# A change to a kernel

A Trainium2 kernel in raw Bass. Each change is traced through the code before it is run; then its result is given, and at the end why.

## The inputs

From the reference program:

~~~python
D_MODEL = 1024
BATCH = 1
SEQ = 1024
DEPTH = 1
HEAD_DIM = 64
N_HEADS_DIL = 8
N_HEADS_SB = 8
DIL_WIDTH = N_HEADS_DIL * HEAD_DIM
SB_WIDTH = N_HEADS_SB * HEAD_DIM
DIL_PATTERNS = ((128, 1), (512, 4), (2048, 16))
BLOCK = 128
ROPE_THETA = 500000.0
ROPE_DIM = HEAD_DIM // 4
N_MEM = 256
N_HEADS_MEM = 4
MEM_HEAD_DIM = 128
MEM_WIDTH = N_HEADS_MEM * MEM_HEAD_DIM
D_FF = -(-(8 * D_MODEL) // (3 * 256)) * 256
IN_COLS = 3 * DIL_WIDTH + 3 * SB_WIDTH + 2 * D_MODEL
RMS_EPS = 1e-6
MAX_POS_OFFSET = 1024
kernel_name = "hybrid_dilated_stickbreak_gated_block"
_drawn_inputs = setup_inputs
def setup_inputs(seed: int = 0) -> dict:
    key = jax.random.key(seed)
    ks = jax.random.split(key, 20)
    def w(k, shape):
        return jax.random.normal(k, shape, jnp.float32) * (shape[-2] ** -0.5)
    def gain(k, shape):
        return 1.0 + 0.01 * jax.random.normal(k, shape, jnp.float32)
    x = jax.random.normal(ks[0], (BATCH, SEQ, D_MODEL), jnp.float32)
    mem = jax.random.normal(ks[1], (BATCH, N_MEM, D_MODEL), jnp.float32)
    offs = jax.random.randint(ks[2], (BATCH, 1), 0, MAX_POS_OFFSET, dtype=jnp.int32)
    positions = offs + jnp.arange(SEQ, dtype=jnp.int32)[None, :]
    return {
        "x": x,
        "mem": mem,
        "positions": positions,
        "g_mix": gain(ks[3], (DEPTH, D_MODEL)),
        "w_in": w(ks[4], (DEPTH, D_MODEL, IN_COLS)),
        "w_up_a": w(ks[5], (DEPTH, DIL_WIDTH, D_MODEL)),
        "w_up_b": w(ks[6], (DEPTH, SB_WIDTH, D_MODEL)),
        "w_out": w(ks[7], (DEPTH, D_MODEL, D_MODEL)),
        "g_mem_q": gain(ks[8], (DEPTH, D_MODEL)),
        "g_mem_kv": gain(ks[9], (DEPTH, D_MODEL)),
        "w_q_mem": w(ks[10], (DEPTH, D_MODEL, MEM_WIDTH)),
        "w_kv_mem": w(ks[11], (DEPTH, D_MODEL, 2 * MEM_WIDTH)),
        "w_o_mem": w(ks[12], (DEPTH, MEM_WIDTH, D_MODEL)),
        "g_ffn": gain(ks[13], (DEPTH, D_MODEL)),
        "w_ffn_gate": w(ks[14], (DEPTH, D_MODEL, D_FF)),
        "w_ffn_up": w(ks[15], (DEPTH, D_MODEL, D_FF)),
        "w_ffn_down": w(ks[16], (DEPTH, D_FF, D_MODEL)),
        "g_final": gain(ks[17], (D_MODEL,)),
    }
def setup_inputs(seed=0):
    import zlib
    import numpy as np
    out = dict(_drawn_inputs(seed))
    spreads = {}
    factors = {'g_mix': 8.0, 'g_mem_q': 8.0, 'g_mem_kv': 8.0, 'g_ffn': 7.79, 'g_final': 5.751}
    for name, (base, spread) in spreads.items():
        noise = np.random.default_rng([zlib.crc32(name.encode()), seed]).standard_normal(out[name].shape)
        drawn = base * np.exp(spread * noise) if base else spread * noise
        out[name] = __import__('jax').numpy.asarray(drawn.astype(out[name].dtype))
    for name, factor in factors.items():
        out[name] = (out[name] * factor).astype(out[name].dtype)
    return out
~~~

## The kernel

This version passes the check below. Parts that the changes do not touch are left out, as marked.

~~~python
from contextlib import ExitStack
import concourse.bass as bass
from concourse import mybir
ALU = mybir.AluOpType
ACT = mybir.ActivationFunctionType
F32 = mybir.dt.float32
F32R = mybir.dt.float32r
I32 = mybir.dt.int32
AX_X = mybir.AxisListType.X
P = 128
T = 1024
D = 1024
KT = D // P
HALF = 512
NB = T // P
HD = 64
PAIRS = 4
NM = 256
# ... lines 19 to 31 left out
N_CHUNKS = len(CHUNKS)
N_A = N_CHUNKS // 2
LAG = 3
SLOTS = N_CHUNKS + LAG + 1
QUERIES = 2 * NB
def width(s):
    return CHUNKS[s][3] * P
def opens(s):
    _, b, c, n = CHUNKS[s]
    return c + n == b + 1
def closes(s):
    return 0 <= s < N_CHUNKS and CHUNKS[s][2] == 0
def query(s):
    return sum(closes(r) for r in range(s))
def siblings(s):
    return [s] if opens(s) else [s - 1, s]
class Plan:
    def __init__(self, names, passes, transposes):
        self.names = names
        self.units = {n: 2 * k for k, n in enumerate(names)}
        self.tile = {n: k for k, n in enumerate(names)}
        self.fill = [[] for _ in range(SLOTS)]
        self.end = {}
        self.turned = {}
        todo = [(n, half, p) for n in names for half in range(2) for p in range(3)]
        assert len(passes) == SLOTS and sum(passes) == len(todo)
        for s in range(SLOTS):
            for _ in range(passes[s]):
                n, half, p = todo.pop(0)
                self.fill[s].append((n, half, p))
# ... lines 62 to 68 stand in the diff
            self.after[engine][slot].append(what)
        for n in names:
            s = self.end[(n, 1)]
            if n in ("KB", "QB"):
                then("act", s + 2, "hi", n)
                then("dve", s + 3, "lo", n)
# ... lines 75 to 92 stand in the diff
SPLIT_NUMBER = {"KB": 3, "QB": 4, "QA": 5, "KA": 6, "TB": 3, "TA": 5}
HEAD_TILES = 3
HEAD_UNITS = 2 * HEAD_TILES
def blk(n, size=P):
    return slice(n * size, (n + 1) * size)
def build(nc, xT, memT, positions, gains, weights, ident_d, rope_d, bias_d, mask_d, outT):
    with ExitStack() as ctx:
        gates_d = nc.dram_tensor("gates_scratch", [2 * KT, P, T], F32, kind="Internal").ap()
        kv_d = nc.dram_tensor("memory_kv_scratch", [4, P, T], F32, kind="Internal").ap()
        o_d = nc.dram_tensor("o_scratch", [KT, P, T], F32, kind="Internal").ap()
# ... lines 103 to 109 left out
        n_hi = keep("n_hi", [P, KT, T], F32R)
        n_lo = keep("n_lo", [P, KT, T], F32R)
        rms = keep("rms", [P, T], F32)
        ident = keep("ident", [P, P], F32)
# ... lines 114 to 118 left out
        def phase(*tensors):
            with ExitStack() as p:
                return [p.enter_context(nc.sbuf_tensor(n, s, d)) for n, s, d in tensors]
        (x_f, sq0, pos_i, ang, rnd, mem_f, mem_r, mg_hi, mg_lo, mem_sq, k_f) = phase(
            ("x_f", [P, KT, T], F32), ("sq0", [P, 2, T], F32), ("pos_i", [P, T], I32), ("ang", [P, T], F32),
            ("rnd", [P, 2, T], F32), ("mem_f", [P, KT, NM], F32), ("mem_r", [P, NM], F32),
            ("mg_hi", [P, KT, NM], F32R), ("mg_lo", [P, KT, NM], F32R), ("mem_sq", [P, KT, NM], F32),
            ("k_f", [P, NM], F32))
        (_, vm_out, _, km_out) = phase(
            ("pad_x", [P, KT // 2, T], F32), ("vm_out", [P, 2, 2, MH * P], F32R),
# ... lines 129 to 142 stand in the diff
        (m_hi, m_lo, _, g_a, g_b, y_a, y_b) = phase(
            ("m_hi", [P, KT, T], F32R), ("m_lo", [P, KT, T], F32R), ("pad_g", [P, EARLY_H, T], F32),
            ("g_a", [P, 2, T], F32), ("g_b", [P, 2, T], F32),
            ("y_a", [P, 4, HALF], F32), ("y_b", [P, 2, HALF], F32))
        (_, h, sq, q_t) = phase(
            ("pad_m", [P, 2 * KT, T], F32), ("h", [P, KT, T], F32), ("sq", [P, T], F32), ("q_t", [P, T], F32))
        (qm_hi, qm_lo, km, vm, p_m, pm_hi, pm_lo) = phase(
            ("qm_hi", [P, MH, T], F32R), ("qm_lo", [P, MH, T], F32R),
            ("km", [P, 2, MH, NM], F32R), ("vm", [P, 2, 2, MH * P], F32R),
            ("p_m", [P, 3, 2, NM], F32), ("pm_hi", [P, 2, 2, 2 * P], F32R), ("pm_lo", [P, 2, 2, 2 * P], F32R))
        (a_hi, a_lo, g_f, u_f) = phase(
            ("a_hi", [P, 2, T], F32R), ("a_lo", [P, 2, T], F32R),
# ... lines 155 to 161 stand in the diff
        w_rounded, w_split, w_begun = sem("w_rounded"), sem("w_split"), sem("w_begun")
        bank_full, bank_free = sem("bank_full"), sem("bank_free")
        act_step, dve_step = sem("act_step"), sem("dve_step")
        squared, summed, mean_full, rms_raw, rms_ready = (
            sem("squared"), sem("summed"), sem("mean_full"), sem("rms_raw"), sem("rms_ready"))
        nhi_ready, nlo_ready = sem("nhi_ready"), sem("nlo_ready")
        ang_ready, sin_ready = sem("ang_ready"), sem("sin_ready")
        swap_in, rope_done = [sem("swap_q"), sem("swap_k")], sem("rope_done")
        qk_hi_s, qk_lo_s = sem("qk_hi"), sem("qk_lo")
        vt_full, vt_hi_s, vt_lo_s = sem("vt_full"), sem("vt_hi"), sem("vt_lo")
# ... lines 172 to 174 left out
        mask_ready, soft_ready, arg_ready = sem("mask_ready"), sem("soft_ready"), sem("arg_ready")
        pt_full, pt_hi_s, pt_lo_s, av_full = sem("pt_full"), sem("pt_hi_s"), sem("pt_lo_s"), sem("av_full")
        o_low_s, o_sum_s, o_out = sem("o_low_s"), sem("o_sum_s"), [sem(f"o_out{n}") for n in range(2)]
# ... lines 178 to 193 left out
        B_ROUND = B_MIX + HEAD_UNITS
        BANKS_ROUND = 2 * len(ROUND.names)
# ... lines 196 to 223 left out
        def _(sp):
# ... lines 225 to 232 left out
            sp.dma_start(ident[:], ident_d).then_inc(ident_in, 16)
            sp.dma_start(bias_A[:], bias_d).then_inc(bias_in, 16)
            sp.dma_start(mask_B[:], mask_d).then_inc(bias_in, 16)
# ... lines 236 to 241 left out
        def _(pool):
            def split(b, loaded, tile_free, number):
# ... lines 244 to 247 left out
                for part in range(2):
                    at = blk(part, HALF)
                    ins = pool.tensor_scalar(w_hi[:, b, at], stage[:, b, at], 1.0, 1.0, ALU.mult, ALU.mult)
                ins.then_inc(w_rounded, 1)
                pool.wait_ge(w_rounded, number)
                for part in range(4):
                    at = blk(part, 2 * P)
                    ins = pool.tensor_tensor(w_lo[:, b, at], stage[:, b, at], w_hi[:, b, at].bitcast(F32), ALU.subtract)
# ... lines 256 to 261 left out
            for c in range(2 * KT):
# ... lines 263 to 265 left out
                pool.tensor_tensor(part, part, sq[:, blk(c % 2, HALF)], ALU.add).then_inc(summed, 1)
        @block.tensor
        def _(pe):
            def passes(bank, units, mv_hi, mv_lo, which, ks, first, last, wait=None):
# ... lines 270 to 285 left out
            def begin_tile(number):
                pe.wait_ge(w_split, number)
            def product(bank, b, half, which=(0, 1, 2), hi=None, lo=None, wait=None):
                hi, lo = hi or n_hi, lo or n_lo
# ... lines 290 to 292 left out
            def mean(number, halves=range(2)):
                pe.wait_ge(summed, number)
# ... lines 295 to 340 left out
            def unit_pass(tile_number, buffer, half, p, banks_read):
                if p == 0:
                    if half == 0:
                        begin_tile(tile_number)
                    pe.wait_ge(bank_free, banks_read)
                lead, last = product(ps[:, half, :], buffer, half, (p,))
                if p == 0 and half == 0:
# ... lines 348 to 356 stand in the diff
                bank = i * BANKS_ROUND + B_ROUND
                def logits(s):
                    m, qb, c, _ = CHUNKS[s]
                    at = slice(c * P, c * P + width(s))
                    q_hi, q_lo, k_hi, k_lo = qk[m]
                    if s == 0:
# ... lines 363 to 369 stand in the diff
                    for n, (a, b) in enumerate(((q_hi, k_hi), (q_hi, k_lo), (q_lo, k_hi))):
                        for h in range(2):
                            hs = slice(h * HD, (h + 1) * HD)
                            ins = pe.matmul(ps[:, 2 + h, 0:width(s)], a[hs, blk(qb)], b[hs, at],
                                            start=(n == 0), stop=(n == 2 and not diagonal))
                    if diagonal:
                        for h in range(2):
                            ins = pe.matmul(ps[:, 2 + h, width(s) - P:width(s)], ident_r[:], mask_r[:],
                                            start=False, stop=True)
                    ins.then_inc(logits_full, 1)
                def transposes(s):
                    pe.wait_ge(p_ready, base + (s + 1))
                    if s:
                        pe.wait_ge(pt_lo_s, base + s)
                    for h in range(2):
                        for n in range(CHUNKS[s][3]):
                            ins = pe.transpose(ps_t[:, h, n, :], rows[:, s % 4, h, blk(n)], ident[:])
# ... lines 387 to 408 stand in the diff
                    if s < N_CHUNKS:
                        logits(s)
                    if 0 <= s - LAG - 1 < N_CHUNKS:
                        attend(s - LAG - 1)
                    if 0 <= s - LAG < N_CHUNKS:
# ... lines 414 to 422 stand in the diff
                            unit_pass(i * TILES_IN + (tile + 1), tile % 2, half, p, bank + (unit - 1))
            for tile in range(3):
                for half in range(2):
                    for p in range(3):
                        unit_pass(W_MIX + tile + 1, tile % 2, half, p, B_MIX + max(0, 2 * tile + half - 1))
            pe.wait_ge(kv_lo_s, 2 * MH)
            for half in range(2):
# ... lines 430 to 436 stand in the diff
            pe.wait_ge(o_lo_s, KT // 2)
            pe.wait_ge(bank_free, B_GATED)
            with pe.Fori(0, KT // 2) as i:
                for b in range(2):
                    begin_tile(i * 2 + (W_GATED + b + 1))
                    for c in range(4):
# ... lines 443 to 446 left out
                        pe.wait_ge(bank_free, i * 8 + (B_GATED + n - 3))
                        lead, last = passes(
                            ps[:, n % 4, :], lambda k: (b, k * P), lambda k: n_hi[:, k, blk(half, HALF)],
                            lambda k: n_lo[:, k, blk(half, HALF)], (0, 1, 2), range(4 * m, 4 * m + 4), True, True)
# ... lines 451 to 453 left out
            with pe.Fori(0, KT // 2) as i:
                for b in range(2):
                    begin_tile(i * 2 + (W_OUT + b + 1))
                    for half in range(2):
                        n = 2 * b + half
                        pe.wait_ge(bank_free, i * 4 + (B_OUT + n - 3))
# ... lines 460 to 468 left out
            def q_pass(t, half, which, wait=None):
                p = which[0]
                if p == 0:
                    if half == 0:
                        begin_tile(W_QM + t + 1)
                    pe.wait_ge(bank_free, B_QM + 2 * t + half - (1 if t else 3))
# ... lines 475 to 483 left out
            pe.wait_ge(bank_free, B_QM)
# ... lines 485 to 523 left out
            pe.wait_ge(bank_free, B_OM)
            pe.wait_ge(om_lo, MU)
            with pe.Fori(0, KT // 4) as i:
                for b in range(2):
                    begin_tile(i * 2 + (W_OM + b + 1))
                    for c in range(4):
                        n = 4 * b + c
                        pe.wait_ge(bank_free, i * 8 + (B_OM + n - 3))
# ... lines 532 to 538 left out
            def wide(b, start, ring_at, wait=None):
                for half in range(2):
                    pe.wait_ge(bank_free, start + (half - 3))
# ... lines 542 to 548 left out
            def down(tile, buffer, start, ring_at):
                for n in range(KT):
# ... lines 551 to 553 left out
                    for half in range(2):
                        c = 2 * n + half
                        pe.wait_ge(bank_free, start + (c - 3))
# ... lines 557 to 586 left out
            for c in range(4):
                pe.wait_ge(bank_free, B_END + c - 3)
# ... lines 589 to 592 left out
            for c in range(2 * KT):
                if c < 4:
                    _, last = last_down(c, (1,), True)
                else:
                    if c == 4:
                        begin_tile(W_END + 2)
                    pe.wait_ge(bank_free, B_END + c - 3)
# ... lines 600 to 607 left out
        def _(act):
# ... lines 609 to 617 left out
            def factors(number):
                if number == 1:
                    act.wait_ge(bank_free, B_MIX)
                else:
                    act.wait_ge(rms_raw, number - 1)
                step(act.activation(rms[:], rms[:], ACT.Ln))
                act.activation(rms[:], rms[:], ACT.Exp, scale=-0.5).then_inc(rms_ready, 1)
            def kv_hi(t):
                if t < MH:
                    act.wait_ge(k_f_ready, t + 1)
                    act.activation(km_out[:, 0, t, :], k_f[:], ACT.Copy).then_inc(kv_hi_s, 1)
                else:
# ... lines 630 to 632 left out
                    act.activation(vm_out[:, 0, mt, blk(pair, NM)], ps[:, 2 + t % 6, 0:NM], ACT.Copy,
                                   scale=r_col[:, mt:mt + 1]).then_inc(kv_hi_s, 1)
# ... lines 635 to 640 left out
            for k in range(KT):
# ... lines 642 to 647 left out
                if k == 3:
                    act.wait_ge(mrms_raw, 1)
                    step(act.activation(mem_r[:], mem_r[:], ACT.Ln))
                    act.activation(mem_r[:], mem_r[:], ACT.Exp, scale=-0.5).then_inc(mrms, 1)
                if k in KEYS_AT:
                    kv_hi(KEYS_AT.index(k))
# ... lines 654 to 666 left out
                act.dma_start(kv_d[2 + a], vm_out[:, a, :, :].rearrange("p m n -> p (m n)").bitcast(F32)).then_inc(kv_out, 16)
            act.wait_ge(kv_out, 64)
            def swap_dma(n, src):
                for head in (0, HD):
                    for to, of in ((0, 8), (8, 0)):
                        act.dma_start(swap[head + to:head + to + 8, :], raw[head + of:head + of + 8, src, :]
                                      ).then_inc(swap_in[n], 16)
# ... lines 674 to 692 stand in the diff
                def row_of(s):
                    return rows[:, s % 4, :, 0:width(s)]
                def exponentials(s):
                    act.wait_ge(max_ready, i * NB + (query(s) + 1))
                    for kind, r in enumerate(siblings(s)):
                        for h in range(2):
                            row, c = rows[:, r % 4, h, 0:width(r)], query(s) % 2 * 2 + h
                            ins = act.activation(row, row, ACT.Exp, scale=HD ** -0.5, bias=stat[:, 1, c:c + 1],
                                                 accum_out=stat[:, 2 + kind, c:c + 1])
                    ins.then_inc(exp_ready, 1)
                def normalise(s):
                    act.wait_ge(inv_ready, i * NB + (query(s) + 1))
                    for r in siblings(s):
                        for h in range(2):
                            row, c = rows[:, r % 4, h, 0:width(r)], query(s) % 2 * 2 + h
                            ins = act.activation(row, row, ACT.Copy, scale=stat[:, 5, c:c + 1])
                        ins.then_inc(p_ready, 1)
                def scaled(s):
                    act.wait_ge(logits_full, base + (s + 1))
                    act.activation(row_of(s), ps[:, 2:4, 0:width(s)], ACT.Copy, scale=HD ** -0.5).then_inc(logits_free, 1)
                def softplus_rest(s):
                    e = e_row[:, s % 2, :, 0:width(s)]
                    n = i * (2 * N_A) + (STEPS_ACT + 2 * (s - N_A))
# ... lines 716 to 718 left out
                    act.activation(e, e, ACT.Exp, scale=-1.0).then_inc(act_step, 1)
                    act.wait_ge(act_step, n + 2)
                    act.activation(e, e, ACT.Ln, bias=1.0).then_inc(soft_ready, 1)
                def weights_of(s):
                    act.wait_ge(arg_ready, i * N_A + (s - N_A + 1))
                    act.activation(row_of(s), row_of(s), ACT.Exp).then_inc(p_ready, 1)
                for s in range(SLOTS + 2):
                    if N_A <= s < N_CHUNKS:
                        scaled(s)
                    u = s - LAG
                    if 0 <= u < N_CHUNKS:
                        n = CHUNKS[u][3]
                        act.wait_ge(pt_full, base + (u + 1))
                        act.activation(pt[:, :, 0:n, 0, :], ps_t[:, :, 0:n, :], ACT.Copy).then_inc(pt_hi_s, 1)
# ... lines 733 to 746 stand in the diff
                        softplus_rest(s)
                    for what, name, *rest in plan.after["act"][s]:
                        unit = plan.units.get(name)
                        if what == "swap":
                            act.wait_ge(bank_free, bank + (unit + 2))
                            if name == "KA":
                                act.wait_ge(rope_done, i * 2 + 3)
                            swap_dma(RAW[name], RAW[name])
                        elif what == "hi":
                            if name[1] == "A":
                                act.wait_ge(rope_done, i * 2 + (3 + RAW[name]))
                            else:
                                act.wait_ge(bank_free, bank + (unit + 2))
                            round_hi(name)
                        elif what == "store":
                            m = int(name[1])
                            act.wait_ge(bank_free, bank + (unit + 2))
                            act.dma_start(gates_d[bass.ds(i * 4 + m, 1), :, :].rearrange("o p n -> p (o n)"),
                                          raw[:, RAW[name], :]).then_inc(gate_out[m % 2], 16)
                    u = s - LAG - 2
                    if closes(u):
                        store_o(i, u)
                    if plan is LAST and s in LOAD_O:
                        act.wait_ge(bank_full, B_GATED)
                        for b in range(2):
                            act.wait_ge(o_out[b], 16 + 16 * (QUERIES // 2 * i + QUERIES // 4))
                        for k in LOAD_O[s]:
                            act.dma_start(n_lo[:, k, :].bitcast(F32), o_d[k]).then_inc(tile_in[k], 16)
                    if plan is LAST and s in ROUND_O:
                        round_o(ROUND_O[s])
            def round_o(k):
                act.wait_ge(tile_in[k], 32)
                act.activation(n_hi[:, k, :], n_lo[:, k, :].bitcast(F32), ACT.Copy).then_inc(o_hi_s, 1)
            def store_o(i, s):
                m, qb, _, _ = CHUNKS[s]
                u = query(s)
                act.wait_ge(o_sum_s, i * QUERIES + (u + 1))
                dst = o_d[bass.ds(i + 4 * "AB".index(m), 1), :, blk(qb)].rearrange("o (h d) q -> d (o h) q", h=2)
                act.dma_start(dst, o_sum[:, u % 2, :, :]).then_inc(o_out[u % 2], 16)
            STEPS_ACT = steps[0]
            act.wait_ge(bias_in, 32)
# ... lines 788 to 793 stand in the diff
            steps[0] += PAIRS * 2 * N_A
            def load_gates(j, b):
                for g, at in ((g_a, 0), (g_b, KT)):
                    act.dma_start(g[:, b, :], gates_d[bass.ds(j + at, 1), :, :].rearrange("o p n -> p (o n)")
                                  ).then_inc(g_in[b], 16)
            for b in range(2):
                act.wait_ge(o_out[b], PAIRS * QUERIES // 2 * 16 + 16)
# ... lines 801 to 810 left out
            def gated(i, more):
                for b in range(2):
# ... lines 813 to 815 left out
                    for half in range(2):
                        act.wait_ge(y_ready, i * 4 + (2 * b + half + 1))
                        apart(act)
                        act.activation(m_hi[:, bass.ds(i * 2 + b, 1), blk(half, HALF)].rearrange("p o n -> p (o n)"),
                                       y_a[:, 2 * b + half, :], ACT.Copy).then_inc(m_hi_s, 1)
# ... lines 821 to 830 left out
            def next_operand(j, number, g, banks):
                act.wait_ge(bank_free, banks)
# ... lines 833 to 836 left out
                act.activation(nj, hj, ACT.Copy, scale=gj).then_inc(nhi_ready, 1)
                act.wait_ge(summed, number + (KT + 1))
# ... lines 839 to 848 left out
            def q_round(t):
                act.wait_ge(bank_free, B_QM + 2 * t + 2)
                act.activation(qm_hi[:, t, :], q_t[:], ACT.Copy).then_inc(qm_hi_s, 1)
            q_round(0)
            for s in range(MU + 4):
                if s < MU:
                    act.wait_ge(mx_ready, s + 1)
                    for j in range(2):
                        c = 2 * (s % 2) + j
                        ins = act.activation(p_m[:, s % 3, j, :], ps[:, 2 + s % 2, blk(j, NM)], ACT.Exp,
                                             scale=P ** -0.5, bias=stat[:, 1, c:c + 1], accum_out=stat[:, 2, c:c + 1])
# ... lines 860 to 868 left out
                if 0 <= u < MU:
                    hd, qp = divmod(u, HU)
                    act.wait_ge(mav_full, u + 1)
                    act.activation(qm_hi[:, hd, blk(qp, 2 * P)], ps[:, 6 + u % 2, 0:2 * P], ACT.Copy).then_inc(om_hi, 1)
# ... lines 873 to 879 left out
            def hidden(f, gate_out_of_psum, number):
                act.wait_ge(bank_free, gate_out_of_psum)
                act.activation(g_f[:, f, :], g_f[:, f, :], ACT.Silu).then_inc(silu_ready, 1)
                act.wait_ge(hidden_ready, number)
                act.activation(a_hi[:, f, :], u_f[:, f, :], ACT.Copy).then_inc(a_hi_s, 1)
# ... lines 885 to 890 left out
            def last_factors(half):
# ... lines 892 to 894 left out
                act.activation(part, part, ACT.Exp, scale=-0.5).then_inc(rms_ready, 1)
            def store(half, k):
                act.wait_ge(out_ready, half * KT + k + 1)
                act.dma_start(outT[k][:, blk(half, HALF)], h[:, k, blk(half, HALF)]).then_inc(out_done, 16)
            for c in range(2 * KT):
                half, j = divmod(c, KT)
                act.wait_ge(bank_free, B_END + c + 1)
                if c >= 2:
                    act.wait_ge(summed, 3 * KT + c)
                act.activation(sq[:, blk(c % 2, HALF)], h[:, j, blk(half, HALF)], ACT.Square).then_inc(squared, 1)
# ... lines 905 to 913 left out
        def _(dve):
# ... lines 915 to 921 left out
            def raw_factors(number):
                dve.wait_ge(mean_full, 2 * number - 2)
                dve.tensor_scalar(rms[:], flat(ps[:, 6:8, :]), EPS, None, ALU.add).then_inc(rms_raw, 1)
# ... lines 925 to 928 left out
            for k in range(KT):
                dve.wait_ge(mg_hi_s, k + 1)
                dve.scalar_tensor_tensor(mg_lo[:, k, :], mem_f[:, k, :], gain[:, G_MEMKV + k:G_MEMKV + k + 1],
                                         mg_hi[:, k, :].bitcast(F32), ALU.mult, ALU.subtract).then_inc(mg_lo_s, 1)
# ... lines 933 to 942 left out
            def kv_lo(t):
                bank = ps[:, 2 + t % 6, 0:NM]
                if t < MH:
# ... lines 946 to 950 left out
                    dve.tensor_tensor(k_f[:], bank, mem_r[:], ALU.mult).then_inc(k_f_ready, 1)
# ... lines 952 to 961 left out
            for k in range(KT):
                dve.wait_ge(nhi_ready, k + 1)
                dve.scalar_tensor_tensor(n_lo[:, k, :], x_f[:, k, :], gain[:, G_MIX + k:G_MIX + k + 1],
                                         n_hi[:, k, :].bitcast(F32), ALU.mult, ALU.subtract).then_inc(nlo_ready, 1)
# ... lines 966 to 968 left out
                dve.tensor_tensor(rms[:], rms[:], sq0[:, k % 2, :], ALU.add).then_inc(summed, 1)
                if k == 2:
                    dve.wait_ge(mmean, 1)
                    dve.tensor_scalar(mem_r[:], ps[:, 7, 0:NM], EPS, None, ALU.add).then_inc(mrms_raw, 1)
# ... lines 973 to 982 left out
            dve.tensor_scalar(rnd[:, 1, :], rnd[:, 1, :], -1.0, pi / 2, ALU.mult, ALU.add).then_inc(ang_ready, 1)
# ... lines 984 to 986 left out
            for half in range(2):
                dve.tensor_scalar(rms[:, blk(half, HALF)], ps[:, half, :], EPS, None, ALU.add).then_inc(bank_free, 1)
            dve.wait_ge(sin_ready, 2)
            step(dve.memset(swap[:], 0.0))
            for b in range(2):
                dve.memset(o_sum[:, b, :, :], 0.0).then_inc(o_out[b], 16)
            for b in range(2):
                dve.memset(raw[:, b, 0:1], 0.0).then_inc(gate_out[b], 16)
# ... lines 995 to 997 left out
            def read_out(name, half, bank_unit):
                dve.wait_ge(bank_full, bank_unit + 1)
                dve.tensor_tensor(raw[:, RAW[name], blk(half, HALF)], ps[:, half, :], rms[:, blk(half, HALF)],
                                  ALU.mult).then_inc(bank_free, 1)
            def lo_part(name, number, filled):
                dst, hi = qk[name[1]][1 if name[0] == "Q" else 3], qk[name[1]][0 if name[0] == "Q" else 2]
                dve.wait_ge(bank_free, filled)
                dve.wait_ge(qk_hi_s, number)
                dve.tensor_tensor(dst[:], raw[:, RAW[name], :], hi[:].bitcast(F32), ALU.subtract).then_inc(qk_lo_s, 1)
            def rope(src, swapped, follow, parts=range(3)):
                x = raw[:, src, :]
                if 0 in parts:
                    dve.wait_ge(swap_in[src], swapped)
                    follow(dve.tensor_tensor(swap[:], swap[:], sin_t[:], ALU.mult))
                if 1 in parts:
# ... lines 1013 to 1025 stand in the diff
            rope(0, 64, step)
            read_out("KA", 1, B_MIX + 3)
            lo_part("QA", 1, B_MIX + 2)
            read_out("VA", 0, B_MIX + 4)
            rope(1, 64, step)
# ... lines 1031 to 1037 stand in the diff
                                  ALU.subtract).then_inc(o_lo_s, 1)
            def round_(i, plan, links):
                base = i * N_CHUNKS
                bank = i * BANKS_ROUND + B_ROUND
                local = [0]
                def link(ins):
                    local[0] += 1
                    ins.then_inc(dve_step, 1)
                    dve.wait_ge(dve_step, i * LINKS + (steps[0] + local[0]))
                def biased(s):
                    _, qb, c, _ = CHUNKS[s]
                    at = T - (qb + 1) * P + c * P
                    dve.wait_ge(logits_full, base + (s + 1))
                    if not opens(s):
                        dve.wait_ge(logits_free, base + s)
                    for h in range(2):
                        u = query(s) % 2 * 2 + h
                        top = stat[:, 0, u:u + 1]
                        apart(dve)
                        ins = dve.tensor_tensor_reduce(
                            out=rows[:, s % 4, h, 0:width(s)], in0=ps[:, 2 + h, 0:width(s)],
                            in1=bias_A[:, at:at + width(s)], scale=1.0,
                            scalar=NEG_MAX if opens(s) else top, op0=ALU.add, op1=ALU.max, accum_out=top)
                    ins.then_inc(logits_free, 1)
                    if closes(s):
# ... lines 1063 to 1066 left out
                def inverses(s):
                    u = query(s) % 2 * 2
                    dve.wait_ge(exp_ready, i * NB + (query(s) + 1))
# ... lines 1070 to 1074 left out
                def remaining(s):
                    w = width(s)
                    row, e = rows[:, s % 4, :, 0:w], e_row[:, s % 2, :, 0:w]
                    dve.wait_ge(soft_ready, i * N_A + (s - N_A + 1))
# ... lines 1079 to 1083 left out
                    link(ins)
                    if not closes(s):
                        link(dve.tensor_copy(stat[:, 6, 0:2], e[:, :, 0]))
                def argument(s):
                    w = width(s)
                    row = rows[:, s % 4, :, 0:w]
                    dve.tensor_tensor(row, row, e_row[:, s % 2, :, 0:w], ALU.subtract).then_inc(arg_ready, 1)
                for s in range(SLOTS + 2):
                    if s < N_A:
                        biased(s)
                    if N_A <= s - 1 < N_CHUNKS:
                        remaining(s - 1)
                    u = s - LAG
                    if 0 <= u < N_CHUNKS:
                        n = CHUNKS[u][3]
                        dve.wait_ge(pt_hi_s, base + (u + 1))
                        dve.tensor_tensor(pt[:, :, 0:n, 1, :], ps_t[:, :, 0:n, :], pt[:, :, 0:n, 0, :].bitcast(F32),
                                          ALU.subtract).then_inc(pt_lo_s, 1)
                    if N_A <= s - 1 < N_CHUNKS:
                        argument(s - 1)
                    if closes(s - 1) and s - 1 < N_A:
                        inverses(s - 1)
                    u = s - LAG - 1
                    if closes(u):
# ... lines 1108 to 1119 stand in the diff
                            rope(RAW[name], i * 64 + 128, link, rest)
                        elif what == "lo":
                            lo_part(name, i * 4 + SPLIT_NUMBER[name], bank + (unit + 2))
                        elif what == "read":
                            split = {"KB": 1, "QB": 2, "QA": 3, "KA": 4, "G0": 5 if plan is ROUND else 3,
                                     "G1": 6 if plan is ROUND else 4}.get(name)
                            stored = {"KB": 1, "QB": 1, "G2": 2, "G3": 2}.get(name)
# ... lines 1127 to 1130 left out
                            read_out(name, rest[0], bank + (unit + rest[0]))
                    if plan is LAST and s - 1 in ROUND_O:
                        o_rest(ROUND_O[s - 1])
                assert local[0] == links
            LINKS = 4 + 2 * N_A + 4 + QUERIES + 4
            dve.wait_ge(bias_in, 32)
            with dve.Fori(0, PAIRS - 1) as i:
                round_(i, ROUND, LINKS)
            round_(PAIRS - 1, LAST, LINKS - 4)
# ... lines 1140 to 1144 left out
            with dve.Fori(0, KT // 2) as i:
                for b in range(2):
                    j = i * 2 + b
                    dve.wait_ge(g_ready, i * 4 + (2 * b + 2))
                    for c in range(4):
# ... lines 1150 to 1153 left out
                        dve.tensor_tensor((ya, yb)[m], ps[:, n % 4, :], (g_a, g_b)[m][:, b, blk(half, HALF)], ALU.mult
                                          ).then_inc(bank_free, 1)
                        if m == 0:
                            continue
                        dve.wait_ge(bank_free, i * 8 + (B_GATED + n + 1))
                        dve.tensor_tensor(ya, ya, yb, ALU.add).then_inc(y_ready, 1)
                        dve.wait_ge(m_hi_s, i * 4 + (2 * b + half + 1))
                        hi = flat(m_hi[:, bass.ds(j, 1), blk(half, HALF)])
                        lo = flat(m_lo[:, bass.ds(j, 1), blk(half, HALF)])
                        dve.tensor_tensor(lo, ya, hi.bitcast(F32), ALU.subtract).then_inc(m_lo_s, 1)
            def add_product(j, bank, start):
                for half in range(2):
# ... lines 1166 to 1168 left out
                    dve.tensor_tensor(hj, ps[:, bank + half, :], hj, ALU.add).then_inc(bank_free, 1)
            def next_operand(j, number, g, start):
                dve.wait_ge(bank_free, start + 2)
                dve.wait_ge(nhi_ready, number + (KT + 1))
                gj = gain[:, bass.ds(j + g, 1)]
                dve.scalar_tensor_tensor(column(n_lo, j), column(h, j), gj, column(n_hi, j).bitcast(F32),
                                         ALU.mult, ALU.subtract).then_inc(nlo_ready, 1)
                dve.wait_ge(squared, number + (KT + 1))
                dve.wait_ge(summed, number + (KT + 1))
                dve.tensor_tensor(rms[:], rms[:], sq[:], ALU.add).then_inc(summed, 1)
# ... lines 1179 to 1194 left out
            def q_read(t, half):
# ... lines 1196 to 1199 left out
                dve.tensor_tensor(q_t[:, blk(half, HALF)], ps[:, half, :], rms[:, blk(half, HALF)], ALU.mult
                                  ).then_inc(bank_free, 1)
            def q_split(t):
                dve.wait_ge(bank_free, B_QM + 2 * t + 2)
                dve.wait_ge(qm_hi_s, t + 1)
                dve.tensor_tensor(qm_lo[:, t, :], q_t[:], qm_hi[:, t, :].bitcast(F32), ALU.subtract).then_inc(qm_lo_s, 1)
# ... lines 1206 to 1208 left out
            for s in range(MU + 4):
# ... lines 1210 to 1228 left out
                if 0 <= u < MU:
                    dve.wait_ge(mt_hi, u + 1)
                    dve.tensor_tensor(pm_lo[:, u % 2, :, :], ps[:, 4 + u % 2, :].rearrange("p (m n) -> p m n", m=2),
                                      pm_hi[:, u % 2, :, :].bitcast(F32), ALU.subtract).then_inc(mt_lo, 1)
                u = s - 3
                if 0 <= u < MU:
                    hd, qp = divmod(u, HU)
                    dve.wait_ge(om_hi, u + 1)
                    dve.tensor_tensor(qm_lo[:, hd, blk(qp, 2 * P)], ps[:, 6 + u % 2, 0:2 * P],
                                      qm_hi[:, hd, blk(qp, 2 * P)].bitcast(F32), ALU.subtract).then_inc(om_lo, 1)
# ... lines 1239 to 1250 left out
            def half_out(dst, unit, bank):
                for half in range(2):
                    dve.wait_ge(bank_full, unit + (half + 1))
                    dve.tensor_tensor(dst[:, blk(half, HALF)], ps[:, bank + half, :], rms[:, blk(half, HALF)],
                                      ALU.mult).then_inc(bank_free, 1)
            def hidden(f, unit, bank, number):
                half_out(u_f[:, f, :], unit, bank)
                dve.wait_ge(bank_free, unit + 2)
                dve.wait_ge(silu_ready, number)
                dve.tensor_tensor(u_f[:, f, :], u_f[:, f, :], g_f[:, f, :], ALU.mult).then_inc(hidden_ready, 1)
                dve.wait_ge(a_hi_s, number)
# ... lines 1262 to 1275 left out
            def last_add(c):
# ... lines 1277 to 1279 left out
                dve.tensor_tensor(hj, ps[:, c % 4, :], hj, ALU.add).then_inc(bank_free, 1)
            def last_raw(half):
                dve.wait_ge(mean_full, 5 + half)
                dve.tensor_scalar(rms[:, blk(half, HALF)], ps[:, 6 + half, :], EPS, None, ALU.add).then_inc(rms_raw, 1)
# ... lines 1284 to 1299 left out
def weight_stream(np, w_in, w_up_a, w_up_b, w_out, w_q_mem, w_kv_mem, w_o_mem, w_ffn_gate, w_ffn_up, w_ffn_down):
# ... lines 1301 to 1320 left out
    def down(pair):
        rows = w_ffn_down[pair * 2 * P:(pair + 1) * 2 * P]
# ... lines 1323 to 1328 left out
def constants(np):
    ident = np.eye(P, dtype=np.float32)
# ... lines 1331 to 1342 left out
def kernel(**inputs):
# ... lines 1344 to 1349 left out
    ident, rope, bias, mask = constants(np)
# ... lines 1351 to 1366 left out
~~~

## The check

Each version is built for the chip and then run in the instruction-level simulator with its race detector on. The run must end, and the outputs must be finite and agree with the reference within bounds. A version can fail by a data race, a semaphore race, a deadlock, NaN or inf, wrong values, a read of memory that it has not written, or a refusal by the build. The simulator fills memory that was never written with NaN and refuses most reads of bytes that still belong to an earlier tile.

## Change 1, to the kernel above

~~~diff
--- before.py
+++ after.py
@@ -62,7 +62,7 @@
                 self.end[(n, half)] = s
             for n, at in transposes.items():
                 if s in at:
-                    self.fill[s].insert(1, (n, at.index(s), None))
+                    self.fill[s].insert(0, (n, at.index(s), None))
                     self.turned[s] = (n, at.index(s))
         self.after = {"dve": [[] for _ in range(SLOTS + 2)], "act": [[] for _ in range(SLOTS + 2)]}
         def then(engine, slot, *what):
@@ -75,18 +75,19 @@
             elif n in ("QA", "KA"):
                 then("act", s + 2, "swap", n)
                 then("dve", s + 3, "rope", n, 0, 1, 2)
-                then("act", s + 4, "hi", n)
-                then("dve", s + 5, "lo", n)
+                free = N_A + (n == "KA") + 1
+                then("act", max(s + 4, free), "hi", n)
+                then("dve", max(s + 5, free + 1), "lo", n)
             elif n[0] == "G":
                 then("act", min(s + 2, SLOTS), "store", n)
         for (n, half), s in self.end.items():
             then("dve", s + 1, "read", n, half)
         for work in self.after["dve"]:
             work.sort(key=lambda w: w[0] == "rope")
-ROUND = Plan(("VB", "KB", "QB", "QA", "KA", "VA", "G0", "G1", "G2", "G3"),
-             [2] * 12 + [3] * 8 + [2] * 4 + [1] * 4, {"TB": (4, 5), "TA": (17, 19)})
-LAST = Plan(("VB", "KB", "QB", "G0", "G1", "G2", "G3"),
-            [2] * 21 + [0] * 7, {"TB": (4, 5)})
+ROUND = Plan(("KB", "QB", "QA", "KA", "VB", "VA", "G0", "G1", "G2", "G3"),
+             [3] * 6 + [2] * 6 + [3, 2] * 5 + [1] * 5 + [0], {"TB": (12, 14), "TA": (18, 20)})
+LAST = Plan(("KB", "QB", "VB", "G0", "G1", "G2", "G3"),
+            [2] * 21 + [0] * 7, {"TB": (10, 12)})
 LOAD_O = {max(LAST.end.values()) + 2 + n: [k for k in (2 * n, 2 * n + 1) if k < KT - 1] for n in range(4)}
 ROUND_O = {min(LOAD_O) + 3 + k: k for k in range(4)}
 RAW = {"QA": 0, "KA": 1, "VA": 2, "KB": 0, "QB": 1, "VB": 2, "G0": 0, "G1": 1, "G2": 0, "G3": 1}
@@ -129,14 +130,14 @@
             ("pad_k", [P, KT, T], F32), ("km_out", [P, 2, MH, NM], F32R))
         (sin_t, cos_t, qkA_q_hi, qkA_q_lo, qkA_k_hi, qkA_k_lo, qkB_q_hi, qkB_q_lo, qkB_k_hi,
          qkB_k_lo, vA, vB, pt, rows, e_row, mask_r, ident_r, _, raw, swap, bias_A, mask_B,
-         o_low, o_sum) = phase(
+         zero_r, o_low, o_sum) = phase(
             ("sin_m", [P, T], F32), ("cos_m", [P, T], F32),
             *[(f"qk{n}", [P, T], F32R) for n in range(8)],
             ("vA", [P, NB, 2, 2, HD], F32R), ("vB", [P, NB, 2, 2, HD], F32R),
             ("pt", [P, 2, 4, 2, P], F32R),
-            ("rows", [P, 4, 2, HALF], F32), ("e_row", [P, 2, 2, HALF], F32), ("mask_r", [P, P], F32R), ("ident_r", [P, P], F32R), ("pad_r", [P, T // 2 - 2 * P], F32),
+            ("rows", [P, 4, 2, HALF], F32), ("e_row", [P, 2, 2, HALF], F32), ("mask_r", [P, P], F32R), ("ident_r", [P, P], F32R), ("pad_r", [P, P], F32),
             ("raw", [P, 3, T], F32), ("swap", [P, T], F32),
-            ("bias_A", [P, T], F32), ("mask_B", [P, P], F32),
+            ("bias_A", [P, T], F32), ("mask_B", [P, P], F32), ("zero_r", [P, P], F32R),
             ("o_low", [HD, 2, 2, P], F32), ("o_sum", [HD, 2, 2, P], F32))
         qk = {"A": (qkA_q_hi, qkA_q_lo, qkA_k_hi, qkA_k_lo), "B": (qkB_q_hi, qkB_q_lo, qkB_k_hi, qkB_k_lo)}
         v_of = {"A": vA, "B": vB}
@@ -155,7 +156,7 @@
             ("g_f", [P, 2, T], F32), ("u_f", [P, 2, T], F32))
         ps = ctx.enter_context(nc.psum_tensor("ps", [P, 8, HALF], F32))
         ps_t = ps[:, 4:6, :].rearrange("p h (n q) -> p h n q", q=P)
-        ps_v = ps[:, 6:8, 2 * P:4 * P].rearrange("p b (n q) -> p b n q", q=P)
+        ps_o = ps[:, 6:8, :].rearrange("p b (h a q) -> p b h a q", h=2, a=2)
         const_in, ident_in, bias_in, pos_in = sem("const_in"), sem("ident_in"), sem("bias_in"), sem("pos_in")
         tile_in = [sem(f"tile{k}_in") for k in range(KT)]
         w_in_s = [sem("w_stage0_in"), sem("w_stage1_in")]
@@ -348,9 +349,9 @@
                     lead.then_inc(w_begun, 1)
                 if p == 2:
                     last.then_inc(bank_full, 1)
-            def v_transposes(half):
+            def v_transposes(half, b):
                 for n in range(4):
-                    ins = pe.transpose(ps_v[:, n // 2, n % 2, :], raw[:, 2, blk(half * 4 + n)], ident[:])
+                    ins = pe.transpose(ps[:, b, blk(n)], raw[:, 2, blk(half * 4 + n)], ident[:])
                 ins.then_inc(vt_full, 1)
             def round_(i, plan):
                 base = i * N_CHUNKS
@@ -363,7 +364,7 @@
                         pe.wait_ge(qk_lo_s, i * 4 + 2)
                     if s == N_A:
                         pe.wait_ge(qk_lo_s, i * 4 + 4)
-                        pe.wait_ge(mask_ready, 2)
+                        pe.wait_ge(mask_ready, 3)
                     if s:
                         pe.wait_ge(logits_free, base + s)
                     diagonal = m == "B" and opens(s)
@@ -387,22 +388,29 @@
                     ins.then_inc(pt_full, 1)
                 def attend(s):
                     m, _, c, n = CHUNKS[s]
-                    turned = plan.turned.get(s + LAG)
+                    turned = plan.turned.get(s + LAG - 1) if opens(s) else None
                     if turned:
                         pe.wait_ge(vt_lo_s, i * 4 + (SPLIT_NUMBER[turned[0]] + turned[1]))
                     if s == 0:
                         pe.wait_ge(vt_lo_s, i * 4 + 2)
+                        pe.wait_ge(mask_ready, 3)
                     if s == N_A:
                         pe.wait_ge(vt_lo_s, i * 4 + 4)
                     pe.wait_ge(pt_lo_s, base + (s + 1))
-                    if opens(s) and s:
-                        pe.wait_ge(o_sum_s, i * QUERIES + query(s))
-                    for kb in range(n):
-                        for h in range(2):
-                            ins = pe.matmul(ps[:, 6 + h, 0:2 * P],
+                    if opens(s) and query(s) >= 2:
+                        pe.wait_ge(o_sum_s, i * QUERIES + (query(s) - 1))
+                    alone = opens(s) and closes(s)
+                    r = 6 + query(s) % 2
+                    if opens(s) and not alone:
+                        pe.matmul(ps[:, r, :], zero_r[:], pt[:, 0, 0:2, :, :].rearrange("p n a q -> p (n a q)"),
+                                  start=True, stop=False)
+                    for h in range(2):
+                        for kb in range(n):
+                            ins = pe.matmul(ps[:, r, blk(h, 2 * P)],
                                             v_of[m][:, c + kb, h, :, :].rearrange("p a d -> p (a d)"),
                                             pt[:, h, kb, :, :].rearrange("p a q -> p (a q)"),
-                                            start=(opens(s) and kb == 0), stop=(closes(s) and kb == n - 1))
+                                            start=(alone and kb == 0),
+                                            stop=(closes(s) and kb == n - 1 and (alone or h == 1)))
                     if closes(s):
                         ins.then_inc(av_full, 1)
                 for s in range(SLOTS):
@@ -414,9 +422,10 @@
                         transposes(s - LAG)
                     for name, half, p in plan.fill[s]:
                         if p is None:
-                            pe.wait_ge(bank_free, bank + (plan.units["V" + name[1]] + 2))
-                            pe.wait_ge(o_sum_s, i * QUERIES + (query(s - LAG - 1) + 1))
-                            v_transposes(half)
+                            pe.wait_ge(bank_free, bank + (plan.units["V" + name[1]] + half + 1))
+                            q = query(s - LAG - 1)
+                            pe.wait_ge(o_sum_s, i * QUERIES + q)
+                            v_transposes(half, 6 + (q + 1) % 2)
                         else:
                             unit = plan.units[name] + half
                             tile = W_MIX + HEAD_TILES + plan.tile[name]
@@ -430,7 +439,7 @@
                 if half:
                     pe.wait_ge(vt_lo_s, half)
                 pe.wait_ge(bank_free, B_MIX + 6)
-                v_transposes(half)
+                v_transposes(half, 5)
             with pe.Fori(0, PAIRS - 1) as i:
                 round_(i, ROUND)
             round_(PAIRS - 1, LAST)
@@ -674,19 +683,17 @@
             def round_hi(name):
                 m, which = name[1], name[0]
                 act.activation(qk[m][0 if which == "Q" else 2][:], raw[:, RAW[name], :], ACT.Copy).then_inc(qk_hi_s, 1)
-            def v_hi(m, half, number):
+            def v_hi(m, half, number, b):
                 act.wait_ge(vt_full, number)
-                for b in range(2):
-                    ins = act.activation(v_of[m][:, blk(2 * half + b, 2), :, 0, :],
-                                         ps_v[:, b, :, :].rearrange("p n (h d) -> p n h d", h=2), ACT.Copy)
-                ins.then_inc(vt_hi_s, 1)
+                act.activation(v_of[m][:, blk(half, 4), :, 0, :],
+                               ps[:, b, :].rearrange("p (n h d) -> p n h d", n=4, h=2), ACT.Copy).then_inc(vt_hi_s, 1)
             for n, name in enumerate(("QA", "KA")):
                 act.wait_ge(bank_free, B_MIX + 2 * n + 2)
                 swap_dma(n, n)
                 act.wait_ge(rope_done, n + 1)
                 round_hi(name)
             for half in range(2):
-                v_hi("A", half, half + 1)
+                v_hi("A", half, half + 1, 5)
             def round_(i, plan):
                 base = i * N_CHUNKS
                 bank = i * BANKS_ROUND + B_ROUND
@@ -733,14 +740,14 @@
                     u = s - LAG - 1
                     if closes(u):
                         act.wait_ge(av_full, i * QUERIES + (query(u) + 1))
-                        act.activation(o_low[:, query(u) % 2, :, :], ps[HD:P, 6:8, 0:P], ACT.Copy).then_inc(o_low_s, 1)
+                        act.activation(o_low[:, query(u) % 2, :, :], ps_o[HD:P, query(u) % 2, :, 0, :], ACT.Copy).then_inc(o_low_s, 1)
                     if N_A <= s - 2 < N_CHUNKS:
                         weights_of(s - 2)
                     if closes(s - 1) and s - 1 < N_A:
                         normalise(s - 1)
                     if s in plan.turned:
                         name, half = plan.turned[s]
-                        v_hi(name[1], half, i * 4 + (SPLIT_NUMBER[name] + half))
+                        v_hi(name[1], half, i * 4 + (SPLIT_NUMBER[name] + half), 6 + (query(s - LAG - 1) + 1) % 2)
                     if closes(s) and s < N_A:
                         exponentials(s)
                     if N_A <= s < N_CHUNKS:
@@ -788,6 +795,7 @@
             act.wait_ge(ident_in, 16)
             act.activation(mask_r[:], mask_B[:], ACT.Copy).then_inc(mask_ready, 1)
             act.activation(ident_r[:], ident[:], ACT.Copy).then_inc(mask_ready, 1)
+            act.activation(zero_r[:], ident[:], ACT.Copy, scale=0.0).then_inc(mask_ready, 1)
             with act.Fori(0, PAIRS - 1) as i:
                 round_(i, ROUND)
             round_(PAIRS - 1, LAST)
@@ -1013,13 +1021,11 @@
                     follow(dve.tensor_tensor(x, x, cos_t[:], ALU.mult))
                 if 2 in parts:
                     dve.tensor_tensor(x, x, swap[:], ALU.add).then_inc(rope_done, 1)
-            def v_lo(m, half, number):
+            def v_lo(m, half, number, b):
+                v = v_of[m][:, blk(half, 4), :, :, :]
                 dve.wait_ge(vt_hi_s, number)
-                for b in range(2):
-                    v = v_of[m][:, blk(2 * half + b, 2), :, :, :]
-                    ins = dve.tensor_tensor(v[:, :, :, 1, :], ps_v[:, b, :, :].rearrange("p n (h d) -> p n h d", h=2),
-                                            v[:, :, :, 0, :].bitcast(F32), ALU.subtract)
-                ins.then_inc(vt_lo_s, 1)
+                dve.tensor_tensor(v[:, :, :, 1, :], ps[:, b, :].rearrange("p (n h d) -> p n h d", n=4, h=2),
+                                  v[:, :, :, 0, :].bitcast(F32), ALU.subtract).then_inc(vt_lo_s, 1)
             read_out("QA", 0, B_MIX)
             read_out("QA", 1, B_MIX + 1)
             read_out("KA", 0, B_MIX + 2)
@@ -1031,7 +1037,7 @@
             read_out("VA", 1, B_MIX + 5)
             lo_part("KA", 2, B_MIX + 4)
             for half in range(2):
-                v_lo("A", half, half + 1)
+                v_lo("A", half, half + 1, 5)
             def o_rest(k):
                 dve.wait_ge(o_hi_s, k + 1)
                 dve.tensor_tensor(n_lo[:, k, :], n_lo[:, k, :].bitcast(F32), n_hi[:, k, :].bitcast(F32),
@@ -1108,12 +1114,12 @@
                         r = query(u) % 2
                         o = o_low[:, r, :, :]
                         dve.wait_ge(o_low_s, i * QUERIES + (query(u) + 1))
-                        link(dve.tensor_tensor(o, ps[0:HD, 6:8, 0:P], o, ALU.add))
+                        link(dve.tensor_tensor(o, ps_o[0:HD, r, :, 0, :], o, ALU.add))
                         dve.wait_ge(o_out[r], i * (QUERIES // 2 * 16) + (query(u) // 2 + 1) * 16)
-                        dve.tensor_tensor(o_sum[:, r, :, :], o, ps[0:HD, 6:8, P:2 * P], ALU.add).then_inc(o_sum_s, 1)
+                        dve.tensor_tensor(o_sum[:, r, :, :], o, ps_o[0:HD, r, :, 1, :], ALU.add).then_inc(o_sum_s, 1)
                     if s in plan.turned:
                         name, half = plan.turned[s]
-                        v_lo(name[1], half, i * 4 + (SPLIT_NUMBER[name] + half))
+                        v_lo(name[1], half, i * 4 + (SPLIT_NUMBER[name] + half), 6 + (query(s - LAG - 1) + 1) % 2)
                     for what, name, *rest in plan.after["dve"][s]:
                         unit = plan.units.get(name)
                         if what == "rope":
~~~

### Trace

1. The diff in order.
- `Plan.fill`: turned transposes go to index 0, so they are issued before that slot's passes.
- `QA`/`KA`: "hi" and "lo" are delayed past `N_A`.
- `ROUND`/`LAST`: new name order and transpose slots, and in `ROUND` new pass counts.
- SBUF phase: `pad_r` shrinks 256 to 128 words, `zero_r` is added, and raw, swap, bias_A and mask_B shift.
- PSUM: `ps_v` is removed and `ps_o` added. V transposes use a whole bank (5 in the head, 6 or 7 in rounds).
- PE: `mask_ready` 3, one output bank per query (`6 + query(s) % 2`), a zero matmul, relaxed `o_sum_s`, new `turned` lookup.
- ACT/DVE: `v_hi`, `v_lo`, `o_low` and `o_sum` follow the new banks, and `zero_r` is written.

2. Counts. Old `[2]*12+[3]*8+[2]*4+[1]*4` has 28 entries, so SLOTS=28, N_CHUNKS=24, N_A=12. New ROUND has 6+6+10+5+1=28 entries summing to 18+12+25+5=60 = 10 names x 6. LAST sums to 42 = 7 x 6. Both asserts hold.

3. SBUF offsets in words. Phase 1 ends with `k_f` at 22784..23040. In the mix phase, `ident_r` ends at 22784, so raw started at 23040 and now starts at 22912. Does raw clobber `k_f`? `raw[:,0,0:128]` now overlaps `k_f[128:256]`. The first writer of raw is DVE's `memset(raw[:, b, 0:1])`, after the `kv_lo` calls. ACT's read of `k_f` increments `kv_hi_s`. The DVE wait on it lies in left-out lines, but PE's `wait_ge(kv_lo_s, 2 * MH)` and `kv_lo`'s use of hi imply it. The first wide write, `read_out("QA", 0, ...)`, is later still. bias_A is now 27008..28032 and mask_B 28032..28160, both clear of phase 1, so their early DMAs are safe. `zero_r` is 28160..28288, and `o_low` still starts at 28288. The total is unchanged.

4. `zero_r`: `activation(zero_r, ident, Copy, scale=0.0)` runs after `ident_in`. ACT increments `mask_ready` a third time; PE waits for 3 in `attend(0)` and at N_A. The later phase's `y_b` may overlay it, but DVE writes `y_b` after matmuls that PE issues after every attend, and matmuls complete in order. Closed.

5. Chunk order is left out. The old transpose wait required `query(u)+1` sums after attending u=slot-4. Slots 4, 5 give u=0, 1, and slots 17, 19 give u=13, 15: all must be closing chunks, or the old code would deadlock. At most four blocks fit a row, so queries 4..7 take two chunks each. This fits A ascending (0..3 single, then pairs 4-5, 6-7, 8-9, 10-11) and B descending (pairs 12-13 to 18-19, then singles). It is an inference, not a printed fact.

6. Does `turned.get(s + LAG - 1) if opens(s)` protect the borrowed bank? A turn at slot t follows attend(t-4); the lookup matches chunk t-2, so t-4 must open a pair. ROUND TB 12, 14 give u=8, 10; TA 18, 20 give 14, 16; LAST 10, 12 give 6, 8. All open pairs under step 5. Were B ascending, u=14 would be single and attend(15) would overwrite bank 7 before `v_lo`: a race. But ascending B conflicts with nothing in the old waits alone, since 13 and 15 would be singles. The old spacing by two favours pairs, so the risk stays small but open.

7. Banks by hand. Slot 12: q=6, transposes in bank 7, waiting for six sums (queries 0..5), so bank 7 is drained. attend(9) closes q6 in bank 6; attend(10) opens q7 in bank 7 after `vt_lo_s` i*4+3. Slot 14: q=7, bank 6, waits for seven sums; attend(12), q8, waits for i*4+4. Slot 18: q=9, bank 6, attend(16) waits i*4+5. Slot 20: bank 7, attend(18) waits i*4+6. ACT and DVE compute the same bank expression.

8. Rounds: `query(s) >= 2` gives no sum wait for queries 0 and 1. With i=1, `pt_lo_s` base+1 is incremented by DVE after all sums of the previous round in its FIFO, and each `o_sum` read waited for ACT's `o_low_s`. So banks 6 and 7 are drained. `o_low[q%2]` is rewritten only after `av_full` of q, behind the sum of q-2.

9. Accumulation. For a single-chunk query, h=0 finishes before h=1 sends `start=True`; by the Trainium skill's PSUM page that clears bits over the bank, not data, so h=0 survives. For pairs, the zero matmul starts all 512 columns, then both heads and both chunks accumulate. V transposes between them are in the other bank. Its moving operand `pt[:,0,0:2]` may hold stale block 1 when n=1; chunks 1..3 wrote it earlier, so it is finite. PE waits for `pt_lo_s` first, and the next `pt` write needs a later `pt_full`. The `(h a q)` view matches `blk(h, 2*P)` with (a q) columns: low rows HD:P at a=0, sums at a=0 and a=1.

10. Head in bank 5. kv banks are drained by `kv_lo_s` 8. Half 1 waits `vt_lo_s` 1. transposes(0) writes banks 4, 5 after `p_ready` 1, which follows DVE's `inverses(0)`, issued after both `v_lo`. Closed.

11. Pass schedule of ROUND. (h0,h1) ends: KB 0,1; QB 2,3; QA 4,5; KA 7,8; VB 10,11; VA 12,14; G0 15,16; G1 17,18; G2 20,21; G3 23,26. Does VA overwrite VB in raw[2] too early? DVE reads VA h0 in slot 13, after `v_lo` half 0 in slot 12, which depends on PE's transposes. VA h1 is slot 15, after `v_lo` half 1 in slot 14. VB half 1, read in slot 12, precedes the turn at 14, and `units + half + 1` counts exactly that. Closed.

12. QA hi goes to slot 13 and KA hi to 14. ACT's `scaled(12)` waits for logits_full of chunk 12, so PE's A logits are complete. Lo parts in 14 and 15 wait for `qk_hi_s` 5 and 6. raw[0] is next written by G0 in slot 16, raw[1] by G1 in 18. KB hi (slot 3) and QB (5) keep numbers 3 and 4. KA swap in slot 10 waits for QA's rope, slot 8. LINKS is unchanged: two ropes, same sums.

13. Deadlock test: PE slot 12 needs q5 (chunk 7, slot 11) and VB h0 (DVE slot 11); slot 18 needs q8 (chunk 13, slot 17). At three passes per slot, unit k in slot k needs unit k-2 read in slot k-1. G3's store is slot 28, within the 30 entries. No cycle.

14. Weight order: tile numbers follow the new names, while `weight_stream`'s body is left out and unchanged. It stays right if it follows `Plan.names`; the printed lines do not decide.

15. Weighing: no certain fault is found. The riskiest access is the opening attend into a bank just used for V transposes, closed by the `vt_lo_s` wait through `turned` given the chunk order of step 5. Residual doubts are that order and the unseen weight stream. The forecast is a pass.

Verdict before the run: it passes the check (chance of passing: 77 in 100).

### Result

The version passed the check. It also gave the right result on a Trainium2 chip.

## Why change 1 passed

A near version deadlocked:

~~~text
DeadlockException: Deadlock detected!
simulate(): machine quiescent with 10 timeline(s) still parked — deadlock:
  Core 0: PE waits for DVE, DVE waits for ACT, ACT waits for PE.
  The program has branches, so an instruction said to be still to come may never run.
  Core 0: PE is stuck at I-1161 (RegisterAlu, just before kernel.py:354): bank_free (Sem118) is 17 and must be >= 18. DVE I-6319 (TensorTensor, kernel.py:1008) adds 1 on each pass of its loop, and DVE is stuck in that loop at I-6609; 113 more instructions would add to it.
[cut]
~~~

From that version to this one:

~~~diff
--- before.py
+++ after.py
@@ -423,5 +423,5 @@
                     for name, half, p in plan.fill[s]:
                         if p is None:
-                            pe.wait_ge(bank_free, bank + (plan.units["V" + name[1]] + 2))
+                            pe.wait_ge(bank_free, bank + (plan.units["V" + name[1]] + half + 1))
                             q = query(s - LAG - 1)
                             pe.wait_ge(o_sum_s, i * QUERIES + q)
~~~

In `ROUND`, `VB` takes slots 9 to 11: half 0 ends in slot 10, half 1 in slot 11. DVE therefore reads half 1 into `raw` in slot 12, after that slot's `v_lo`. PE issues the first `TB` transposes in the same slot 12, now at index 0.

Those transposes read only blocks 0 to 3, which are half 0, read out in DVE's slot 11. The line `pe.wait_ge(bank_free, bank + (plan.units["V" + name[1]] + half + 1))` asks for that read and no more. For half 1, in slot 14, it asks for the read of slot 12.

The near version waited for both halves. For half 0 its wait, `+ 2`, exceeds the new one, `half + 1`, by exactly 1, and the message shows a shortfall of exactly 1: `bank_free` 17, needed 18. The missing increment is most likely the half 1 `read_out`. DVE could not reach it, because `v_lo` waits for `vt_hi_s` from ACT's `v_hi`, which waits for `vt_full` from the transposes PE was holding back. The message names that cycle of engines; which waits hold DVE and ACT is read from the code.

The deciding rule comes from the code: an engine meets its waits in program order, so PE must not wait for an increment that DVE issues after a wait on PE's own later work. The simulator and the chip run both gave right results.

The trace in hindsight. The forecast was right. Step 13 decided it: slot 12 needs only `VB` half 0, read in DVE's slot 11; step 11 adds that half 1 is read in slot 12 and that `units + half + 1` fits. The trace did not name the `v_lo` before the read as what makes a stricter wait fatal. Step 5 inferred the chunk order from left-out `CHUNKS`, and steps 6, 7, 9 and 13 rest on it. Step 14 left the weight stream's order open. The right results settle that the weights arrive in the new order, and show no failure from the chunk order.

To carry over. When a transfer is moved to the front of a slot, check for each half that the other engine issues the awaited increment before its own wait on that transfer; a wait for one half too many can close a cycle.
